# A change to a kernel

A Trainium2 kernel in Tile. Each change is traced through the code before it is run; then its result is given, and at the end why.

## The inputs

From the reference program:

~~~python
D_MODEL = 1024
BATCH = 1
SEQ = 1024
DEPTH = 1
HEAD_DIM = 64
BLK = 128
A_GROUPS = ((128, 1), (512, 4), (2048, 16))
A_HEADS = 4
B_Q_HEADS = 8
B_KV_HEADS = 2
B_WINDOW = 128
C_HEADS = 4
N_BRANCH = 3
NUM_BUCKETS = 32
MAX_DISTANCE = max(w for w, _ in A_GROUPS)
D_FF = 4 * D_MODEL
CONV_WIDTH = 3
EPS = 1e-6
A_WIDTH = A_HEADS * HEAD_DIM
B_WIDTH = B_Q_HEADS * HEAD_DIM
C_WIDTH = C_HEADS * HEAD_DIM
B_GROUP = B_Q_HEADS // B_KV_HEADS
N_A_GROUP_HEADS = len(A_GROUPS) * A_HEADS
N_BIAS_HEADS = N_A_GROUP_HEADS + B_Q_HEADS
A_QKV_COLS = 3 * N_A_GROUP_HEADS * HEAD_DIM
B_Q_COLS = B_WIDTH
B_KV_COLS = 2 * B_KV_HEADS * HEAD_DIM
C_QKV_COLS = 3 * C_WIDTH
GATE_COLS = N_BRANCH * D_MODEL
OFF_B_Q = A_QKV_COLS
OFF_B_KV = OFF_B_Q + B_Q_COLS
OFF_C = OFF_B_KV + B_KV_COLS
OFF_GATE = OFF_C + C_QKV_COLS
IN_COLS = OFF_GATE + GATE_COLS
SCALE = HEAD_DIM ** -0.5
kernel_name = 'hybrid_dilated_swa_stickbreak_convffn'
_drawn_inputs = setup_inputs
def setup_inputs(seed: int = 0) -> dict:
    key = jax.random.key(seed)
    ks = jax.random.split(key, 17)
    def nrm(k, shape, scale):
        return jax.random.normal(k, shape, jnp.float32) * scale
    def gain(k):
        return 1.0 + nrm(k, (DEPTH, D_MODEL), 0.1)
    return {
        'x': nrm(ks[0], (BATCH, SEQ, D_MODEL), 1.0),
        'rel_bias': nrm(ks[1], (NUM_BUCKETS, N_BIAS_HEADS), 0.5),
        'attn_pre_norm': gain(ks[2]),
        'w_in': nrm(ks[3], (DEPTH, D_MODEL, IN_COLS), D_MODEL ** -0.5),
        'b_gate': nrm(ks[4], (DEPTH, N_BRANCH, D_MODEL), 0.1),
        'sinks': nrm(ks[5], (DEPTH, B_Q_HEADS), 0.5),
        'w_br_a': nrm(ks[6], (DEPTH, A_WIDTH, D_MODEL), A_WIDTH ** -0.5),
        'w_br_b': nrm(ks[7], (DEPTH, B_WIDTH, D_MODEL), B_WIDTH ** -0.5),
        'w_br_c': nrm(ks[8], (DEPTH, C_WIDTH, D_MODEL), C_WIDTH ** -0.5),
        'w_out': nrm(ks[9], (DEPTH, D_MODEL, D_MODEL), D_MODEL ** -0.5),
        'attn_post_norm': gain(ks[10]),
        'ffn_pre_norm': gain(ks[11]),
        'w_up': nrm(ks[12], (DEPTH, D_MODEL, 2 * D_FF), D_MODEL ** -0.5),
        'conv_w': nrm(ks[13], (DEPTH, CONV_WIDTH, 2 * D_FF), CONV_WIDTH ** -0.5),
        'conv_b': nrm(ks[14], (DEPTH, 2 * D_FF), 0.02),
        'w_down': nrm(ks[15], (DEPTH, D_FF, D_MODEL), D_FF ** -0.5),
        'ffn_post_norm': gain(ks[16]),
    }
def setup_inputs(seed=0):
    import zlib
    import numpy as np
    out = dict(_drawn_inputs(seed))
    spreads = {}
    factors = {'sinks': 8.0, 'conv_b': 3.48}
    for name, (base, spread) in spreads.items():
        noise = np.random.default_rng([zlib.crc32(name.encode()), seed]).standard_normal(out[name].shape)
        drawn = base * np.exp(spread * noise) if base else spread * noise
        out[name] = __import__('jax').numpy.asarray(drawn.astype(out[name].dtype))
    for name, factor in factors.items():
        out[name] = (out[name] * factor).astype(out[name].dtype)
    return out
~~~

## The kernel

This version passes the check below. Parts that the changes do not touch are left out, as marked.

~~~python
import math
from contextlib import ExitStack
import numpy as np
import concourse.bass as bass
import concourse.tile as tile
from concourse import mybir
from concourse._compat import with_exitstack
F32 = mybir.dt.float32
F32R = mybir.dt.float32r
BF16 = mybir.dt.bfloat16
AF = mybir.ActivationFunctionType
ALU = mybir.AluOpType
PSUM = bass.MemoryType.PSUM
DRAM = bass.MemoryType.DRAM
P = 128
T = 1024
D = 1024
KT = D // P
DFF = 4096
NB = T // P
EPS = 1e-6
SCALE = 0.125
# ... lines 23 to 30 left out
C_NEG, C_L, C_NL, C_ID, C_SEL = 0, 128, 256, 384, 512
NQK = 21
# ... lines 33 to 61 left out
def decoder_kernel(ctx, tc, x, rel_bias, attn_pre, w_in, b_gate, sinks, w_br_a, w_br_b, w_br_c,
# ... lines 63 to 68 left out
    const = ctx.enter_context(tc.tile_pool(name="const", bufs=1))
    mb = ExitStack()
    mbuf = mb.enter_context(tc.tile_pool(name="mbuf", bufs=1))
    scratch = ctx.enter_context(tc.tile_pool(name="scratch", bufs=1, space=DRAM))
# ... lines 73 to 75 left out
    ident = const.tile([P, P], F32, name="ident")
# ... lines 77 to 81 left out
    qk_d = scratch.tile([NQK, 2, P, T], F32, name="qk_d")
    v_d = scratch.tile([9, P, NB, P], F32, name="v_d")
# ... lines 84 to 86 left out
    def dram_bc(v):
        return bass.AP(v.tensor, v.offset, [[0, P], [1, v.shape[-1]]])
    def rstd_of(pool, ss, tag):
        ms = pool.tile([P, 1], F32, tag=tag + "m", name="ms", bufs=4)
        nc.vector.tensor_scalar(ms, ss, 1.0 / D, EPS, op0=ALU.mult, op1=ALU.add)
        rs = pool.tile([P, 1], F32, tag=tag + "r", name="rs", bufs=4)
        nc.gpsimd.tensor_tensor(rs, ms, half[:, 0:1], op=ALU.pow)
        return rs
    def split(hi, lo, src, scale=1.0):
        nc.scalar.activation(hi, src, AF.Copy, scale=scale)
# ... lines 97 to 100 left out
    def sub(o, a, b):
        nc.vector.tensor_tensor(o, a, b, op=ALU.subtract)
    def add(o, a, b):
        nc.vector.tensor_tensor(o, a, b, op=ALU.add)
    PASSES = ((0, 0), (0, 1), (1, 0))
    def mm3_steps(ps, st, mv, nk, start=True, stop=True, **kw):
# ... lines 107 to 113 left out
        for _ in mm3_steps(*args, **kw):
            pass
    def tok(n):
        return slice(512 * n, 512 * n + 512)
# ... lines 118 to 154 left out
    class Strassen:
# ... lines 156 to 158 left out
        def mv(self, name):
# ... lines 160 to 163 left out
        def weights(self):
            if len(self.raw) == len(self.got):
                self.load()
            self.got.append(weights_first(self.raw[len(self.got)]))
        def rest(self, f):
            weights_rest(self.wb, self.w, self.pairs[f][1], self.got[f], f == 0)
        def first(self):
# ... lines 171 to 173 left out
            mm3(a, W["P1"], self.mv("11"), 4)
            mm3(b, W["P2"], self.mv("21"), 4)
            self.begun.append((a, b))
        def products(self, f, ug, uv):
            W, (a, b) = self.got[f], self.begun[f]
            nc.scalar.copy(ug[:, tok(0)], a)
            add(ug[:, tok(0)], ug[:, tok(0)], b)
            mm3(a, W["P6"], self.mv("T2"), 4, **CH)
            nc.scalar.copy(ug[:, tok(1)], a)
            c = self.bank_b("st_c")
            mm3(c, W["P5"], self.mv("T1"), 4)
            nc.scalar.copy(uv[:, tok(1)], c)
            mm3(a, W["P7"], self.mv("T3"), 4, **CH)
            add(uv[:, tok(1)], uv[:, tok(1)], a)
            mm3(c, W["P3"], self.mv("22"), 4, **CH)
            add(ug[:, tok(1)], ug[:, tok(1)], c)
            mm3(a, W["P4"], self.mv("T4"), 4, **CH)
            nc.scalar.copy(uv[:, tok(0)], a)
        def products_begin(self, f, ug, uv):
            W, (a, b) = self.got[f], self.begun[f]
            c, d = self.bank_b("st_c"), self.bank_d("st_d")
            mm3(c, W["P5"], self.mv("T1"), 4)
            mm3(d, W["P3"], self.mv("22"), 4)
            nc.scalar.copy(ug[:, tok(0)], a)
            add(ug[:, tok(0)], ug[:, tok(0)], b)
            mm3(a, W["P6"], self.mv("T2"), 4, **CH)
            nc.scalar.copy(ug[:, tok(1)], a)
            add(ug[:, tok(1)], ug[:, tok(1)], c)
            add(ug[:, tok(1)], ug[:, tok(1)], d)
            nc.scalar.copy(uv[:, tok(1)], c)
            mm3(a, W["P7"], self.mv("T3"), 4, **CH)
            add(uv[:, tok(1)], uv[:, tok(1)], a)
            mm3(a, W["P4"], self.mv("T4"), 4, **CH)
            nc.scalar.copy(uv[:, tok(0)], a)
        def run(self, ubuf, last=None):
            n = len(self.pairs)
            for f in range(n):
# ... lines 211 to 216 left out
                if f + 2 < n:
                    self.weights()
# ... lines 219 to 221 left out
    def operand(S, hbuf, name):
        pool, tag = {"T2": (hbuf, "HA"), "T1": (hbuf, "HB"), "T3": (hbuf, "HC"),
                     "T4": (mbuf, "WP"), "22": (mbuf, "M1")}[name]
        S.B[name] = pool.tile([P, 2, 4, 512], F32R, tag=tag, name="b" + name)
    def operand_build(S, hfs, ks, cols):
        f11, f21 = hfs[0][:, ks, cols], hfs[0][:, slice(4 + ks.start, 4 + ks.stop), cols]
        f12, f22 = hfs[1][:, ks, cols], hfs[1][:, slice(4 + ks.start, 4 + ks.stop), cols]
        def put_b(name, src):
            split(S.B[name][:, 0, ks, cols], S.B[name][:, 1, ks, cols], src)
        def t1():
            nc.gpsimd.tensor_tensor(f11, f12, f11, op=ALU.subtract)
            put_b("T1", f11)
        def t23():
            nc.gpsimd.tensor_tensor(f12, f22, f12, op=ALU.subtract)
            put_b("22", f22)
            sub(f11, f22, f11)
            put_b("T2", f11)
            put_b("T3", f12)
        def t4():
            sub(f21, f21, f11)
            put_b("T4", f21)
        return t1, t23, t4
    p1a = ExitStack()
    hbuf = p1a.enter_context(tc.tile_pool(name="hbuf", bufs=1))
# ... lines 246 to 260 stand in the diff
    pairs = [(QA + 2 * g + p, KA + 2 * g + p) for p in range(2) for g in range(3)]
    pairs += [(QB, QB + 1), (QB + 2, QB + 3), (QC, KC), (QC + 1, KC + 1)]
    pairs += [(VA + 2 * g, VA + 2 * g + 1) for g in range(3)] + [(VC, VC + 1), (KB, VB)]
    pairs += [(GT + 2 * i, GT + 2 * i + 1) for i in range(12)]
    proj = Strassen(w_in, pairs, lambda name: pse.tile([P, 512], F32, tag="e", name=name), bank_z)
    proj.wb = wb
    xts = [(hbuf if n == 0 else mbuf).tile([P, 4, D], F32, tag="HA" if n == 0 else "WP", name=f"x{n}") for n in range(2)]
    xts = [xts[tt // 4][:, tt % 4, :] for tt in range(NB)]
    for tt in range(NB):
# ... lines 270 to 275 left out
    ps = bank_z("ps_g0")
    nc.tensor.transpose(ps[:, :KT], grow, ident[:KT, :KT])
# ... lines 278 to 280 left out
    hfs = [mbuf.tile([P, KT, 512], F32, tag=t, name=f"hf{n}") for n, t in enumerate(("HD", "M0"))]
    def rms(tt):
        ss = wb.tile([P, 1], F32, tag="ss", name="ss", bufs=8)
        nc.scalar.activation(junk[:, tt % 2], xts[tt], AF.Square, accum_out=ss)
        rs = rstd_of(wb, ss, "a")
        nc.vector.tensor_scalar(xts[tt], xts[tt], rs, None, op0=ALU.mult)
    def to_channels(grp, k):
        ps = bank_z("ps_xT")
        for i in range(4):
            nc.tensor.transpose(ps[:, i * P : i * P + P], xts[4 * grp + i][:, k * P : k * P + P], ident)
        nc.scalar.activation(hfs[grp][:, k, :], ps, AF.Copy, scale=g_attn[:, k : k + 1])
    for tt in range(4):
        rms(tt)
    proj.weights()
# ... lines 295 to 301 left out
    proj.weights()
# ... lines 303 to 305 left out
    builds = [operand_build(proj, hfs, slice(k, k + 1), slice(0, 512)) for k in range(4)]
# ... lines 307 to 316 left out
    ubuf = mbuf.tile([P, 2, 2, T], F32, tag="M0", name="ubuf")
# ... lines 318 to 320 left out
    def init_vectors():
        buf = mbuf.tile([P, 4096], F32, tag="HD", name="ibuf")
# ... lines 323 to 338 left out
        for s in range(4):
            h0, nh = 4 * s, (4 if s < 3 else 8)
            ps = bank_z("ps_rv")
# ... lines 342 to 356 left out
    QK = [c for pr in pairs for c in pr if c < GT and not (VA <= c < VA + 6 or c == VB or c >= VC)]
    VS = [c for pr in pairs for c in pr if VA <= c < VA + 6 or c == VB or VC <= c < GT]
    hst = {}
    def keep_qk(c, u, r):
        dil = dil_of(c)
        scale = SCALE if QA <= c < KA or QB <= c < KB or QC <= c < KC else 1.0
        hi, lo = (hst["b"][:, r, part, :] for part in range(2))
# ... lines 364 to 366 left out
        nc.scalar.activation(res(hi.bitcast(F32R)), src, AF.Copy, scale=scale)
        if scale == 1.0:
            nc.vector.tensor_tensor(res(lo.bitcast(F32R)), src, res(hi), op=ALU.subtract)
        else:
            nc.vector.scalar_tensor_tensor(res(lo.bitcast(F32R)), src, scale, res(hi), op0=ALU.mult, op1=ALU.subtract)
        nc.gpsimd.dma_start(qk_d[QK.index(c)].rearrange("a p t -> p a t"), hst["b"][:, r])
    def keep_v(c, u, r):
        dil = dil_of(c)
        if T // dil < P:
            by_r = hst["b"][:, r, 1, :]
            nc.scalar.copy(by_r.rearrange("p (r l) -> p r l", r=dil), by_residue(u, dil))
            u, dil = by_r, 1
        v = hst["b"][:, r, 0, :].rearrange("p (i c) -> p i c", i=NB)
        for n in range(2):
            ps = bank_z("ps_v")
            for i in range(4):
                b = 4 * n + i
                r, l = divmod(b * P, T // dil)
                t0 = dil * l + r
                nc.tensor.transpose(ps[:, i * P : i * P + P], u[:, t0 : t0 + dil * (P - 1) + 1 : dil], ident)
            nc.vector.tensor_copy(v[:, 4 * n : 4 * n + 4, :], ps.rearrange("p (i c) -> p i c", i=4))
        nc.gpsimd.dma_start(v_d[VS.index(c)], v)
    def keep(f, us):
        if f in (0, 14):
            hst["b"] = mbuf.tile([P, 2, 2, T], F32, tag="HD", name="hst")
        for r in range(2):
            c, u = pairs[f][r], us[r]
            if c in QK:
                keep_qk(c, u, r)
            elif c in VS:
                keep_v(c, u, r)
            else:
                i = c - GT
                hst["sig"] = nc.scalar.activation(u, u, AF.Sigmoid, bias=bg[:, i : i + 1])
                nc.gpsimd.dma_start(gate_d[i], u)
        if f == 13:
            init_vectors()
    ph1, pr1 = ExitStack(), ExitStack()
    units_up = []
# ... lines 406 to 412 stand in the diff
        off = rep_d.offset + h0 * P * 384 + (255 if own_only else 127)
        nc.sync.dma_start(b[:, :, :w], bass.AP(rep_d.tensor, off, [[383, P], [P * 384, 2], [1, w]]))
        if own_only:
            nc.vector.memset(b[64:128, :, 0:64], NEG)
        return b
    HR = (slice(0, 64), slice(64, 128))
    own_rows = HR
# ... lines 420 to 432 stand in the diff
    def load_k(pool, u, c, heads=(0, 1)):
        u["k"], u["kl"] = [], pool.tile([P, T], F32R, tag="kl", name="kl")
        for hh in range(2):
            if hh == 0 or heads[0] != heads[1]:
                t = pool.tile([P, T], F32R, tag=f"k{hh}", name=f"k{hh}")
                fill_k(t, c, heads[hh])
            u["k"].append(t)
            load_rows(u["kl"][HR[hh]], qk_d[QK.index(c), 1, HR[heads[hh]]])
    def load_v(pool, u, c):
        u["v"] = pool.tile([P, NB, P], F32, tag="v", name="v")
        nc.sync.dma_start(u["v"], v_d[VS.index(c)])
    def load_A(p, g):
        def go(pool, u):
            if "bias" not in u:
                u["bias"] = bias_pair(4 * g + 2 * p, g == 2)
            load_q(pool, u, QA + 2 * g + p)
            load_k(pool, u, KA + 2 * g + p)
            load_v(pool, u, VA + 2 * g + p)
        return go
    def load_B(p):
        def go(pool, u):
            u["bias"] = bias_pair(12 + 2 * p, False)
            load_q(pool, u, QB + p)
            load_k(pool, u, KB, (p // 2, p // 2))
# ... lines 457 to 481 stand in the diff
    psb.close()
# ... lines 483 to 499 stand in the diff
    nc.vector.tensor_copy(tri, cst[:, : 2 * P].rearrange("p (a b) -> p a b", a=2))
    Lm, NLm = tri[:, 0, :], tri[:, 1, :]
    csel = ap.tile([P, 512], F32, tag="s", name="csel", bufs=3)
    nc.sync.dma_start(csel[:64, : 3 * P], consts[:64, C_SEL : C_SEL + 3 * P])
    sel = units_up[0].tile([64, 3, P], F32R, name="sel")
    nc.vector.tensor_copy(sel, csel[:64, : 3 * P].rearrange("p (a b) -> p a b", a=3))
    zeros = units_up[0].tile([P, 512], BF16, name="zeros")
    nc.vector.memset(zeros, 0.0)
    wT = sm.tile([64, 512], F32R, name="wT", bufs=1)
    nc.vector.tensor_copy(wT, zeros[:64])
    o_hl = {}
    def open_o(br, tag, half=0):
        t = mbuf.tile([P, 2, 2, T], F32R, tag=tag, name="o_hl")
        for k in range(2):
            for n in range(2):
# ... lines 515 to 598 stand in the diff
                    i, w = i0 + b, ws[b]
                    mm_qk(z[:, b, :w], hh, q, k, (q, k, kl), slice(i * P, i * P + P), slice((i + 1) * P - w, (i + 1) * P))
                s = ap.tile([P, 2, 2 * P], F32, tag="s", name="s_ab", bufs=3)
                for b in range(2):
                    w = ws[b]
                    boff = 2 * P - w if banded else 0
# ... lines 605 to 613 stand in the diff
            for hh in range(2):
                ps = psd.tile([P, 4, P], F32, tag="d", name="ps_pT")
                slots = [(b, c) for b in range(2) for c in range(ws[b] // P)]
                for n, (b, c) in enumerate(slots):
                    nc.tensor.transpose(ps[:, n, :], prs[hh][:, b, c * P : c * P + P], ident)
                pT = ap.tile([P, 4, P], F32, tag="pT", name="pT")
                nc.vector.tensor_copy(pT[:, : len(slots), :], ps[:, : len(slots), :])
                out_.append(pT)
            return slots, out_
        def values(i0, ws, slots, pTs, o):
            for n, (b, c) in enumerate(slots):
                i, nch = i0 + b, ws[b] // P
                for hh in range(2):
                    nc.tensor.matmul(o[HR[hh], (i % 4) * P : (i % 4) * P + P],
                                     v[:, i - (nch - 1) + c, vcol(hh) : vcol(hh) + 64], pTs[hh][:, n, :],
                                     start=(c == 0), stop=(c == nch - 1))
        live = scores(0)
        yield
        for n in range(4):
            i0 = 2 * n
            nxt = scores(i0 + 2) if n < 3 else None
            yield
# ... lines 636 to 658 stand in the diff
                return
            nr, nl = dil // 2, 512 // dil
            for m in range(2):
                nc.scalar.copy(num[m].rearrange("p (l r) -> p r l", r=dil)[:, n * nr : n * nr + nr, :],
                               o.rearrange("p (r l) -> p r l", r=nr)[:, :, m * nl : m * nl + nl])
# ... lines 664 to 670 stand in the diff
                for r in range(4):
                    nc.gpsimd.dma_start(sd.rearrange("(b a r) s -> r a b s", b=2, r=4)[r],
                                        st[:, 2 * r : 2 * r + 2].rearrange("a b h s -> a b (h s)"))
            else:
                for rr in range(2):
                    nc.gpsimd.dma_start(sd.rearrange("(l i r) s -> r l i s", i=8, r=2)[rr],
# ... lines 677 to 683 stand in the diff
        nc.vector.tensor_tensor(mn, stats[0][:, :, :, 0], stats[1][:, :, :, 0], op=ALU.min)
        nc.vector.tensor_tensor(mn, mn, stats[2][:, :, :, 0], op=ALU.min)
        cg = sm.tile([P, NB, 3, 2], F32, tag="cg", name="cg")
        den = sm.tile([P, NB, 2], F32, tag="den", name="den")
        tmp = sm.tile([P, NB, 2], F32, tag="tmp", name="tmp")
        for g in range(3):
            nc.vector.tensor_tensor(cg[:, :, g, :], mn, stats[g][:, :, :, 0], op=ALU.subtract)
        nc.scalar.activation(cg, cg, AF.Exp)
        for g in range(3):
            d = den if g == 0 else tmp
            nc.vector.tensor_tensor(d, cg[:, :, g, :], stats[g][:, :, :, 1], op=ALU.mult)
            if g > 0:
                nc.vector.tensor_tensor(den, den, tmp, op=ALU.add)
        nc.vector.reciprocal(den, den)
        for g in range(3):
            nc.vector.tensor_tensor(cg[:, :, g, :], cg[:, :, g, :], den, op=ALU.mult)
        yield
        for n in range(2):
            ps = psd.tile([P, 512], F32, tag="d", name="ps_w")
            for i in range(4):
                nc.tensor.transpose(ps[:6, i * P : i * P + P], cg[:, 4 * n + i].rearrange("a g h -> a (g h)"), ident)
            nc.scalar.copy(wT[0:6], ps[:6])
            nc.vector.tensor_tensor(wT[32:38], ps[:6], wT[0:6].bitcast(F32), op=ALU.subtract)
            yield
            ob = ap.tile([P, 512], F32, tag="ob", name="ob", bufs=1)
            for g in range(3):
                pw = psd.tile([P, 512], F32, tag="d", name="pw")
                nc.tensor.matmul(pw, sel[:, g, :], wT, start=True, stop=True)
                if g == 0:
                    nc.vector.tensor_tensor(ob, pw, nums[g][n], op=ALU.mult)
                else:
                    nc.vector.tensor_tensor(nums[g][n], pw, nums[g][n], op=ALU.mult)
                    nc.vector.tensor_tensor(ob, ob, nums[g][n], op=ALU.add)
            put_o(0, p, n, ob)
            yield
    def att_B(p, u):
        kv = p // 2
# ... lines 721 to 744 stand in the diff
    def branch(br, wb, nk, bank, pool, first):
        for d in range(KT):
            raw = wa.tile([P, KT, P], F32, tag="raw", name="wb_raw")[:, :nk]
            nc.sync.dma_start(raw, wb[0][:, d * P : d * P + P].rearrange("(k p) c -> p k c", p=P))
            gates = [pool.tile([P, 512], F32, tag="ab", name="gate", bufs=4) for _ in range(2)]
            for n in range(2):
                nc.sync.dma_start(gates[n], gate_d[br * KT + d, :, tok(n)])
            w = wa.tile([P, 2, 4, P], F32R, tag="hl", name="wb_hl", bufs=4)
            split(w[:, 0, :nk], w[:, 1, :nk], raw)
            for n in range(2):
                pb = bank("ps_b")
                yield from mm3_steps(pb, lambda part, k: w[:, part, k, :],
                                     lambda part, k: o_hl[br, k, n][part], nk)
                dst, gate = merged[n][:, d, :], gates[n]
                if first:
                    nc.vector.tensor_tensor(dst, pb, gate, op=ALU.mult)
                else:
                    nc.vector.tensor_tensor(gate, pb, gate, op=ALU.mult)
# ... lines 763 to 778 stand in the diff
                loads[n + 1](units_up[(n + 1) % 2], states[n + 1])
            side = sides.get(n, iter(()))
            for m, _ in enumerate(atts[n](states[n])):
                if m >= 1:
                    next(side, None)
                yield
# ... lines 785 to 810 stand in the diff
        pass
    ph1.close()
    ps1.close()
    psx.close()
    pr1.close()
    px2 = ExitStack()
    gp = px2.enter_context(tc.tile_pool(name="gp", bufs=4, side="right"))
    pse = ctx.enter_context(tc.tile_pool(name="pse2", bufs=5, space=PSUM))
    def bank_e(name):
        return pse.tile([P, 512], F32, tag="e", name=name)
    hbuf = mb.enter_context(tc.tile_pool(name="hbuf2", bufs=1))
    HT = ("HA", "HB", "HC")
    wo_t = {}
    def load_wo(pool, tag, kp):
        t = pool.tile([P, 2, 2, D], F32R, tag=tag, name=f"wo{kp}")
        for k in range(2):
# ... lines 827 to 831 left out
            yield
        wo_t[kp] = t
    def all_wo():
        for kp in range(1, 4):
            yield from load_wo(hbuf, HT[kp - 1], kp)
    wo = all_wo()
    for n, _ in enumerate(branch(1, w_br_b, 4, bank_d, gp, False)):
        if n % 8 == 7:
            next(wo, None)
    for _ in wo:
        pass
    for _ in load_wo(mbuf, "WP", 0):
        pass
    px2.close()
    b0x = ExitStack()
    b0 = b0x.enter_context(tc.tile_pool(name="b02", bufs=1, side="right"))
# ... lines 848 to 851 left out
    yp = p3.enter_context(tc.tile_pool(name="yp", bufs=2))
    gpost = yp.tile([P, D], F32, name="gpost", bufs=1)
    nc.gpsimd.dma_start(gpost, dram_bc(attn_post))
    gpre = yp.tile([P, D], F32, name="gpre", bufs=1)
    nc.gpsimd.dma_start(gpre, dram_bc(ffn_pre))
    hfs = []
    def out_proj(tt):
        n, i = tt // 4, tt % 4
        cols = slice(i * P, i * P + P)
        m_hl = []
        for kh in range(2):
            t = yp.tile([P, 2, 4, P], F32R, tag="mhl", name="m_hl", bufs=3)
            split(t[:, 0], t[:, 1], merged[n][:, 4 * kh : 4 * kh + 4, cols])
            m_hl.append(t)
        ys = [bank_e("ps_y") for _ in range(2)]
        for c in range(2):
            ks = (2, 3, 4, 5, 6, 7, 0, 1)
            mm3(ys[c], lambda part, k: m_hl[ks[k] // 4][:, part, ks[k] % 4, :],
                lambda part, k: wo_t[ks[k] // 2][:, ks[k] % 2, part, tok(c)], KT)
        return ys
    def residual(tt, ys):
        n, i = tt // 4, tt % 4
        cols = slice(i * P, i * P + P)
        if i == 0:
            hfs.append(mbuf.tile([P, KT, 512], F32, tag="HD" if n == 0 else "M0", name=f"hf{n}"))
# ... lines 877 to 879 left out
        ss = yp.tile([P, 2], F32, tag="ss", name="ss3", bufs=4)
# ... lines 881 to 884 left out
        rs = rstd_of(yp, ss[:, 0:1], "b")
# ... lines 886 to 890 left out
        nc.scalar.activation(y, xt, AF.Square, accum_out=s2)
# ... lines 892 to 914 left out
    for cols in (slice(0, 384), slice(384, 512)):
        for go in operand_build(up, hfs, slice(0, 4), cols):
            go()
        if cols.start == 0:
            p3.close()
            up.wb = wbx.enter_context(tc.tile_pool(name="wb2", bufs=2))
            up.rest(0)
    ubuf = mbuf.tile([P, 2, 2, T], F32, tag="M0", name="ubuf")
    ybuf = mbuf.tile([P, 2, 2, T], F32, tag="HD", name="ybuf")
# ... lines 924 to 936 left out
    def open_p4a():
        b0x.close()
        p4ax.append(ctx.enter_context(tc.tile_pool(name="p4a", bufs=2, side="right")))
# ... lines 940 to 944 left out
    p4 = ctx.enter_context(tc.tile_pool(name="p4", bufs=2))
    NK = NF // 2
# ... lines 947 to 957 left out
    def down_product(banks, make, start, stagger=0):
# ... lines 959 to 966 left out
        for kk in range(0, NK, 2):
# ... lines 968 to 983 left out
        for _ in down_product(*args):
# ... lines 985 to 1012 left out
    def finish(n, m):
        rows = slice((4 * n + m) * P, (4 * n + m + 1) * P)
        parts = [yq[f"{n + 1}{c + 1}"][:, m, :] for c in range(2)]
        ss = p4.tile([P, 2], F32, tag="ss", name="ssf", bufs=4)
# ... lines 1017 to 1024 left out
        rs = rstd_of(p4, ss[:, 0:1], "f")
# ... lines 1026 to 1039 left out
    for n in "st":
        res.append(p4.tile([P, NK, 512], F32, name=n + "_res", bufs=1))
# ... lines 1042 to 1059 left out
        for _ in finish(0, m):
# ... lines 1061 to 1078 left out
def kernel(**inputs):
# ... lines 1080 to 1082 left out
    consts, onehot = shape_constants()
# ... lines 1084 to 1086 left out
    for name, a in feed.items():
        arrays[f"in_{name}_dram"] = a
        args.append(nc.dram_tensor(f"in_{name}_dram", a.shape, mybir.dt.from_np(a.dtype), kind="ExternalInput").ap())
    for i, (shape, dtype) in enumerate(_OUTS):
        args.append(nc.dram_tensor(f"out_{i}_dram", shape, mybir.dt.from_np(np.dtype(dtype)), kind="ExternalOutput").ap())
# ... lines 1092 to 1095 left out
~~~

## The check

Each version is built for the chip and then run in the instruction-level simulator with its race detector on. The run must end, and the outputs must be finite and agree with the reference within bounds. A version can fail by a data race, a semaphore race, a deadlock, NaN or inf, wrong values, a read of memory that it has not written, or a refusal by the build. The simulator fills memory that was never written with NaN and refuses most reads of bytes that still belong to an earlier tile. Tile gives a tile its slot at its first write; tiles of one tag take their slots in the order in which the code first writes them, while other ready work may be reordered; a deadlock over slots is found when the kernel is built.

## Change 1, to the kernel above

~~~diff
--- before.py
+++ after.py
@@ -246,15 +246,13 @@
     b0x = ExitStack()
     b0 = b0x.enter_context(tc.tile_pool(name="b0", bufs=1, side="right"))
     psx = ExitStack()
-    psz = psx.enter_context(tc.tile_pool(name="psz", bufs=1, space=PSUM))
+    psz = psx.enter_context(tc.tile_pool(name="psz", bufs=2, space=PSUM))
     psb = ExitStack()
     pse = psb.enter_context(tc.tile_pool(name="pse", bufs=3, space=PSUM))
     wbx = ExitStack()
     wb = wbx.enter_context(tc.tile_pool(name="wb", bufs=2))
-    zn = [0]
     def bank_z(name):
-        zn[0] += 1
-        return psz.tile([P, 512], F32, tag="zy"[zn[0] % 2], name=name)
+        return psz.tile([P, 512], F32, tag="z", name=name)
     QA, KA, VA = OFF_AQ // P, OFF_AK // P, OFF_AV // P
     QB, KB, VB = OFF_BQ // P, OFF_BK // P, OFF_BV // P
     QC, KC, VC, GT = OFF_CQ // P, OFF_CK // P, OFF_CV // P, OFF_G // P
@@ -406,7 +404,7 @@
     def open_first_unit():
         b0x.close()
         units_up.append(pr1.enter_context(tc.tile_pool(name="ua", bufs=1, side="right")))
-        first_unit["bias"] = bias_pair(0, False)
+        first_unit["bias"] = bias_pair(4, False)
     def bias_pair(h0, own_only):
         w = P if own_only else 2 * P
         b = units_up[0].tile([P, 2, 2 * P], F32, tag="bias", name="bias", bufs=2)
@@ -420,13 +418,13 @@
     other_rows = (HR[1], HR[0])
     def load_rows(dst, src):
         nc.sync.dma_start(dst.bitcast(F32), src)
-    def fill_q(ts, c):
+    def fill_q(ts, c, cols=slice(0, T)):
         for hh in range(2):
             for part, rs in enumerate((own_rows[hh], other_rows[hh])):
-                load_rows(ts[hh][rs], qk_d[QK.index(c), part, HR[hh]])
-    def fill_k(t, c, hh):
+                load_rows(ts[hh][rs, cols], qk_d[QK.index(c), part, HR[hh], cols])
+    def fill_k(t, c, hh, cols=slice(0, T)):
         for rs in HR:
-            load_rows(t[rs], qk_d[QK.index(c), 0, HR[hh]])
+            load_rows(t[rs, cols], qk_d[QK.index(c), 0, HR[hh], cols])
     def load_q(pool, u, c):
         u["q"] = [pool.tile([P, T], F32R, tag=f"q{hh}", name=f"q{hh}") for hh in range(2)]
         fill_q(u["q"], c)
@@ -457,25 +455,30 @@
             load_v(pool, u, VB)
         return go
     cu = {}
-    def load_C(p):
+    cu = {}
+    def load_C_qk(p, cols=slice(0, T)):
         if p == 0:
-            cu["qk"] = mbuf.tile([P, 4, T], F32R, tag="M0", name="c_qk")
-            cu["m"] = mbuf.tile([P, 4, T], F32, tag="M1", name="c_m")
-            cu["sp"] = mbuf.tile([P, 2, 2, 2, 512], F32R, tag="HD", name="c_sp")
-            cu["zs"] = cu["m"][:, 2:4].rearrange("p a (b t) -> p a b t", b=2)
-        u = {"q": [cu["qk"][:, hh] for hh in range(2)], "k": [cu["qk"][:, 2 + hh] for hh in range(2)],
-             "kl": ap.tile([P, T], F32R, tag="ckl", name="c_kl", bufs=1), "v": cu["m"][:, 1].rearrange("p (i c) -> p i c", i=NB)}
-        fill_q(u["q"], QC + p)
+            cu["qk"] = mbuf.tile([P, 4, T], F32R, tag="HD", name="c_qk")
+        fill_q([cu["qk"][:, hh] for hh in range(2)], QC + p, cols)
         for hh in range(2):
-            fill_k(u["k"][hh], KC + p, hh)
-            load_rows(u["kl"][HR[hh]], qk_d[QK.index(KC + p), 1, HR[hh]])
-        nc.sync.dma_start(u["v"], v_d[VS.index(VC + p)])
-        return u
+            fill_k(cu["qk"][:, 2 + hh], KC + p, hh, cols)
+    def load_C_rest(p, cols=slice(0, T)):
+        if p == 0:
+            cu["kl"] = mbuf.tile([P, 8, 512], F32R, tag="M0", name="c_kl")
+            cu["v"] = mbuf.tile([P, 8, 512], F32, tag="M1", name="c_v")
+        kl = cu["kl"][:, 6:8].rearrange("p a t -> p (a t)")
+        for hh in range(2):
+            load_rows(kl[HR[hh], cols], qk_d[QK.index(KC + p), 1, HR[hh], cols])
+        bl = slice(cols.start // P, cols.stop // P)
+        v = cu["v"][:, 6:8].rearrange("p a (i c) -> p (a i) c", c=P)
+        nc.sync.dma_start(v[:, bl], v_d[VS.index(VC + p), :, bl])
+        return dict(q=[cu["qk"][:, hh] for hh in range(2)], k=[cu["qk"][:, 2 + hh] for hh in range(2)], kl=kl, v=v)
     proj.post = keep
     first_unit = {}
     def last():
         open_first_unit()
-        load_A(0, 0)(units_up[0], first_unit)
+        load_A(0, 1)(units_up[0], first_unit)
+        load_C_qk(0)
     proj.run(ubuf, last)
     wbx.close()
     p1a.close()
@@ -483,17 +486,22 @@
     with tc.issue_after(hst["sig"].ins):
         nc.scalar.preload_act_table_set("natural_log_exp_and_others")
     ps1 = ExitStack()
-    pst = ps1.enter_context(tc.tile_pool(name="pst", bufs=2, space=PSUM))
     pso = ps1.enter_context(tc.tile_pool(name="pso", bufs=1, space=PSUM))
     ap = ph1.enter_context(tc.tile_pool(name="att", bufs=2))
     sm = ph1.enter_context(tc.tile_pool(name="small", bufs=2))
     units_up.append(ph1.enter_context(tc.tile_pool(name="ub", bufs=1)))
-    nsink = sm.tile([P, 8], F32, name="nsink", bufs=1)
-    psink = sm.tile([P, 8], F32, name="psink", bufs=1)
-    nc.sync.dma_start(psink, dram_bc(sinks))
-    nc.vector.tensor_scalar(nsink, psink, -1.0, None, op0=ALU.mult)
-    negd = units_up[0].tile([P, P], F32, name="negd")
-    nc.sync.dma_start(negd, consts[:, C_NEG : C_NEG + P])
+    sinks_row = sm.tile([P, 8], F32, name="sinks_row", bufs=1)
+    nc.sync.dma_start(sinks_row, dram_bc(sinks))
+    nsink = sm.tile([P, 8, 2], F32, name="nsink", bufs=1)
+    psink = sm.tile([P, 8, 2], F32, name="psink", bufs=1)
+    for b in range(2):
+        nc.vector.tensor_copy(psink[:, :, b], sinks_row)
+        nc.vector.tensor_scalar(nsink[:, :, b], sinks_row, -1.0, None, op0=ALU.mult)
+    negd = units_up[0].tile([P, 2, P], BF16, name="negd")
+    cneg = ap.tile([P, 512], F32, tag="s", name="cneg", bufs=3)
+    nc.sync.dma_start(cneg[:, :P], consts[:, C_NEG : C_NEG + P])
+    nc.vector.tensor_copy(negd[:, 0, :], ident)
+    nc.vector.tensor_copy(negd[:, 1, :], cneg[:, :P])
     cst = ap.tile([P, 512], F32, tag="s", name="cst", bufs=3)
     nc.sync.dma_start(cst[:, : 2 * P], consts[:, C_L : C_L + 2 * P])
     tri = units_up[0].tile([P, 2, P], F32R, name="tri")
@@ -515,84 +523,76 @@
                 o_hl[br, 2 * half + k, n] = [t[:, k, part, tok(n)] for part in range(2)]
     def put_o(br, k, n, src):
         split(*o_hl[br, k, n], src)
-    def mm_qk(z, hh, st, mv, low, ss, ms):
+    def mm_qk(z, hh, st, mv, low, ss, ms, stop=True):
         q, k, kl, r = *low, HR[hh]
         nc.tensor.matmul(z, st[hh][:, ss], mv[hh][:, ms], start=True, stop=False)
         a, b = (q[hh], kl) if st is q else (kl, q[hh])
-        nc.tensor.matmul(z, a[r, ss], b[r, ms], start=False, stop=True)
+        nc.tensor.matmul(z, a[r, ss], b[r, ms], start=False, stop=stop)
     def att_C(p, u):
         q, k, kl, v = u["q"], u["k"], u["kl"], u["v"]
-        steps = [(qh, j) for qh in range(2) for j in range(4 * qh + 3, -1, -1)]
-        banks, live = {}, {}
-        def logits(qh, j):
-            diag = j >= 4 * qh
-            c0 = P * (j - 4 * qh) if diag else 0
-            w = 512 - c0
-            out_ = []
-            par = steps.index((qh, j)) % 2
+        steps = [(c, j) for c in range(4) for j in range(2 * c + 1, -1, -1)]
+        banks = {}
+        def two(t):
+            return t.rearrange("p (h t) -> p h t", h=2)
+        def logits(n):
+            c, j = steps[n]
+            c0 = P if j == 2 * c + 1 else 0
+            z = two(bank_z("z_c"))
             for hh in range(2):
-                z = psz.tile([P, 512], F32, tag="z", name="z_c")
-                mm_qk(z[:, :w], hh, k, q, (q, k, kl), slice(j * P, j * P + P),
-                      slice(512 * qh + c0, 512 * qh + 512))
-                zs = cu["zs"][:, par, hh]
-                d0 = 0
-                if diag:
-                    nc.vector.tensor_tensor(zs[:, :P], z[:, :P], negd, op=ALU.add)
-                    d0 = P
-                if w > d0:
-                    nc.vector.tensor_copy(zs[:, d0:w], z[:, d0:w])
-                ab = ap.tile([P, 512], F32, tag="ab", name="ab", bufs=4)
-                nc.scalar.activation(ab[:, :w], zs[:, :w], AF.Abs)
-                nc.scalar.activation(ab[:, :w], ab[:, :w], AF.Exp, scale=-1.0)
-                nc.scalar.activation(ab[:, :w], ab[:, :w], AF.Ln, bias=1.0)
-                nc.vector.scalar_tensor_tensor(ab[:, :w], zs[:, :w], 0.0, ab[:, :w], op0=ALU.max, op1=ALU.add)
-                parts = [cu["sp"][:, par, hh, n] for n in range(2)]
-                nc.gpsimd.tensor_copy(parts[0][:, :w], ab[:, :w])
-                nc.gpsimd.tensor_tensor(parts[1][:, :w], ab[:, :w], parts[0][:, :w].bitcast(F32), op=ALU.subtract)
-                out_.append((zs, parts))
-            return c0, w, out_
-        def weights(qh, j, c0, w, items):
-            if j == 4 * qh + 3:
-                o = pso.tile([P, 512], F32, tag="o", name="o_c")
-                nc.tensor.matmul(o, zeros[:, :P], zeros, start=True, stop=False)
-                cums = [pst.tile([P, 512], F32, tag="t", name="cum") for _ in range(2)]
-                for cum in cums:
-                    nc.tensor.matmul(cum, zeros[:, :P], zeros, start=True, stop=True)
-                banks[qh] = (o, cums)
-            o, cums = banks[qh]
+                mm_qk(z[:, hh, c0:], hh, k, q, (q, k, kl), slice(j * P, j * P + P),
+                      slice(256 * c + c0, 256 * c + 256), j < 2 * c)
+                if j >= 2 * c:
+                    nc.tensor.matmul(z[:, hh, c0 : c0 + P], negd[:, 0, :], negd[:, 1, :], start=False, stop=True)
+            ab = two(ap.tile([P, 512], F32, tag="ab", name="ab", bufs=4))[:, :, c0:]
+            sp = [two(cu["kl"][:, 2 * (n % 3) + part])[:, :, c0:] for part in range(2)]
+            z, zs = z[:, :, c0:], two(cu["v"][:, n % 3])[:, :, c0:]
+            nc.vector.tensor_copy(zs, z)
+            z = zs
+            nc.scalar.activation(ab, z, AF.Abs)
+            nc.scalar.activation(ab, ab, AF.Exp, scale=-1.0)
+            nc.scalar.activation(ab, ab, AF.Ln, bias=1.0)
+            nc.vector.scalar_tensor_tensor(ab, z, 0.0, ab, op0=ALU.max, op1=ALU.add)
+            nc.scalar.activation(sp[0], ab, AF.Copy)
+            nc.gpsimd.tensor_tensor(sp[1], ab, sp[0].bitcast(F32), op=ALU.subtract)
+            return c, j, c0, z, sp
+        def weights(n, c, j, c0, z, sp):
+            if j == 2 * c + 1:
+                banks["o"] = pso.tile([P, 512], F32, tag="o", name="o_c")
+                nc.tensor.matmul(banks["o"], zeros[:, :P], zeros, start=True, stop=False)
+                banks["cum"] = two(pso.tile([P, 512], F32, tag="cum", name="cum"))
+                nc.tensor.matmul(banks["cum"], zeros[:, :P], zeros, start=True, stop=True)
+            cum, w = banks["cum"][:, :, c0:], z
+            for part in sp:
+                nc.tensor.matmul(cum, Lm, part, start=False, stop=True, skip_group_check=True)
+            sub(w, z, cum)
+            nc.scalar.activation(w, w, AF.Exp)
+            return w
+        def carry(n, c, j, c0, z, sp, w):
+            o, cum = banks["o"], banks["cum"][:, :, c0:]
+            if j > 0:
+                for part in sp:
+                    nc.tensor.matmul(cum, NLm, part, start=False, stop=True, skip_group_check=True)
             for hh in range(2):
-                zs, parts = items[hh]
-                for part in parts:
-                    nc.tensor.matmul(cums[hh][:, c0:], Lm, part[:, :w], start=False, stop=True, skip_group_check=True)
-                nc.vector.tensor_tensor(zs[:, :w], zs[:, :w], cums[hh][:, c0:], op=ALU.subtract)
-                nc.scalar.activation(zs[:, :w], zs[:, :w], AF.Exp)
-        def carry(qh, j, c0, w, items):
-            o, cums = banks[qh]
-            if j > 0:
-                for hh in range(2):
-                    for part in items[hh][1]:
-                        nc.tensor.matmul(cums[hh][:, c0:], NLm, part[:, :w], start=False, stop=True, skip_group_check=True)
-            for hh in range(2):
-                nc.tensor.matmul(o[HR[hh], c0:], v[:, j, HR[hh]], items[hh][0][:, :w], start=False, stop=(j == 0))
+                nc.tensor.matmul(o[HR[hh], c0:256], v[:, j, HR[hh]], w[:, hh], start=False, stop=(j == 0))
             if j == 0:
-                ob = ap.tile([P, 512], F32, tag="oc", name="oc", bufs=4)
-                nc.scalar.copy(ob, o)
-                o_c.append((p, qh, ob))
-        live = logits(*steps[0])
+                if c % 2 == 0:
+                    o_c.append((p, c // 2, ap.tile([P, 512], F32, tag="oc", name="oc", bufs=4)))
+                nc.scalar.copy(o_c[-1][2][:, 256 * (c % 2) : 256 * (c % 2) + 256], o[:, :256])
+        live = logits(0)
         yield
-        for n, st in enumerate(steps):
-            nxt = logits(*steps[n + 1]) if n + 1 < len(steps) else None
+        for n in range(len(steps)):
+            nxt = logits(n + 1) if n + 1 < len(steps) else None
             yield
-            weights(*st, *live)
+            w = weights(n, *live)
             yield
-            carry(*st, *live)
+            carry(n, *live, w)
             live = nxt
     o_c = []
     def att_AB(u, vcol, bias, banded, own, negm, soften, done):
         q, k, kl, v = u["q"], u["k"], u["kl"], u["v"]
         def scores(i0):
             ws = [P if own(i) else 2 * P for i in (i0, i0 + 1)]
-            prs = []
+            ss = []
             for hh in range(2):
                 z = psd.tile([P, 2, 2 * P], F32, tag="d", name="z_ab")
                 for b in range(2):
@@ -605,9 +605,9 @@
                     nc.vector.tensor_tensor_reduce(
                         out=s[:, b, :w], in0=z[:, b, :w], in1=bias[:, hh, boff : boff + w], scale=-1.0,
                         scalar=3.0e38, op0=ALU.add, op1=ALU.min, accum_out=negm(hh, i0 + b))
-                pr = ap.tile([P, 2, 2 * P], F32, tag="e", name="pr", bufs=4)
-                soften(hh, i0, s, pr, ws)
-                prs.append(pr)
+                ss.append(s)
+            prs = [ap.tile([P, 2, 2 * P], F32, tag="e", name="pr", bufs=4) for _ in range(2)]
+            soften(i0, ss, prs, ws)
             return ws, prs
         def transposed(ws, prs):
             out_ = []
@@ -636,23 +636,23 @@
             slots, pTs = transposed(*live)
             yield
             if n % 2 == 0:
-                o = psz.tile([P, 512], F32, tag="y", name="o_ab")
+                o = pso.tile([P, 512], F32, tag="oab", name="o_ab")
             values(i0, live[0], slots, pTs, o)
             if n % 2 == 1:
                 done(n // 2, o)
             live = nxt
-    a_state = {0: ([], []), 1: ([], [])}
+    a_state = {0: ({}, {}), 1: ({}, {})}
     def att_A(p, g, u):
         dil = A_DIL[g]
         stats, nums = a_state[p]
         bias = u["bias"]
         num = [ap.tile([P, 512], F32, tag="x", name="num", bufs=8) for _ in range(2)]
         st = sm.tile([P, NB, 2, 2], F32, tag="st", name="st", bufs=4)
-        def soften(hh, i0, s, pr, ws):
-            for b in range(2):
-                w = ws[b]
-                nc.scalar.activation(pr[:, b, :w], s[:, b, :w], AF.Exp, scale=-1.0,
-                                     bias=st[:, i0 + b, hh, 0:1], accum_out=st[:, i0 + b, hh, 1:2])
+        def soften(i0, ss, prs, ws):
+            for hh in range(2):
+                for b, w in enumerate(ws):
+                    nc.scalar.activation(prs[hh][:, b, :w], ss[hh][:, b, :w], AF.Exp, scale=-1.0,
+                                         bias=st[:, i0 + b, hh, 0:1], accum_out=st[:, i0 + b, hh, 1:2])
         def done(n, o):
             if g == 0:
                 nc.scalar.copy(num[n], o)
@@ -664,7 +664,7 @@
         yield from att_AB(u, lambda hh: 64 * hh, bias, g != 2,
                           lambda i: g == 2 or (g == 1 and i % 2 == 0) or i == 0,
                           lambda hh, i: st[:, i, hh, 0:1], soften, done)
-        nums.append(num)
+        nums[g] = num
         if g > 0:
             sd = scratch.tile([T, 4], F32, name=f"sd{p}{g}")
             if g == 1:
@@ -677,7 +677,7 @@
                                         st[64 * rr : 64 * rr + 64].rearrange("l i h s -> l i (h s)"))
             st = sm.tile([P, NB, 2, 2], F32, tag="stn", name="stn")
             nc.gpsimd.dma_start(st.rearrange("a i h s -> a i (h s)"), sd.rearrange("(i a) s -> a i s", a=P))
-        stats.append(st)
+        stats[g] = st
     def combine(p):
         stats, nums = a_state[p]
         mn = sm.tile([P, NB, 2], F32, tag="mn", name="mn")
@@ -721,24 +721,26 @@
         bias = u["bias"]
         nms = {}
         def negm(hh, i):
-            if i % 2 == 0:
-                nms[hh] = sm.tile([P, 2], F32, tag="nm", name="nm", bufs=4)
-            return nms[hh][:, i % 2 : i % 2 + 1]
-        def soften(hh, i0, s, pr, ws):
-            h, nm = 2 * p + hh, nms[hh]
-            nc.vector.tensor_scalar(nm, nm, nsink[:, h : h + 1], None, op0=ALU.min)
-            es = sm.tile([P, 2], F32, tag="es", name="es", bufs=4)
-            nc.scalar.activation(es, nm, AF.Exp, bias=psink[:, h : h + 1])
-            l = sm.tile([P, 2], F32, tag="l", name="l", bufs=4)
-            for b in range(2):
-                w = ws[b]
-                nc.scalar.activation(pr[:, b, :w], s[:, b, :w], AF.Exp, scale=-1.0,
-                                     bias=nm[:, b : b + 1], accum_out=l[:, b : b + 1])
-            nc.vector.tensor_tensor(l, l, es, op=ALU.add)
+            if hh == 0 and i % 2 == 0:
+                nms["n"] = sm.tile([P, 2, 2], F32, tag="nm", name="nm", bufs=4)
+            return nms["n"][:, hh, i % 2 : i % 2 + 1]
+        def soften(i0, ss, prs, ws):
+            nm, h = nms["n"], slice(2 * p, 2 * p + 2)
+            nc.vector.tensor_tensor(nm, nm, nsink[:, h], op=ALU.min)
+            es = sm.tile([P, 2, 2], F32, tag="es", name="es", bufs=4)
+            add(es, nm, psink[:, h])
+            nc.scalar.activation(es, es, AF.Exp)
+            l = sm.tile([P, 2, 2], F32, tag="l", name="l", bufs=4)
+            for hh in range(2):
+                for b, w in enumerate(ws):
+                    nc.scalar.activation(prs[hh][:, b, :w], ss[hh][:, b, :w], AF.Exp, scale=-1.0,
+                                         bias=nm[:, hh, b : b + 1], accum_out=l[:, hh, b : b + 1])
+            add(l, l, es)
             nc.vector.reciprocal(l, l)
-            for b in range(2):
-                w = ws[b]
-                nc.vector.tensor_scalar(pr[:, b, :w], pr[:, b, :w], l[:, b : b + 1], None, op0=ALU.mult)
+            for hh in range(2):
+                for b, w in enumerate(ws):
+                    pr = prs[hh][:, b, :w]
+                    nc.scalar.activation(pr, pr, AF.Copy, scale=l[:, hh, b : b + 1])
         yield from att_AB(u, lambda hh: 64 * kv, bias, True, lambda i: i == 0,
                           negm, soften, lambda n, o: put_o(1, p, n, o))
     merged = []
@@ -763,16 +765,17 @@
                     nc.gpsimd.tensor_tensor(dst, dst, gate, op=ALU.add)
     def bank_d(name):
         return psd.tile([P, 512], F32, tag="d", name=name)
-    def bank_c(name):
-        return pst.tile([P, 512], F32, tag="t", name=name)
     open_o(0, "WP")
     states = [first_unit] + [{} for _ in range(9)]
-    loads = [load_A(p, g) for p in range(2) for g in range(3)] + [load_B(p) for p in range(4)]
-    atts = [lambda u, p=p, g=g: att_A(p, g, u) for p in range(2) for g in range(3)]
+    loads = [load_A(p, g) for p in range(2) for g in (1, 2, 0)] + [load_B(p) for p in range(4)]
+    atts = [lambda u, p=p, g=g: att_A(p, g, u) for p in range(2) for g in (1, 2, 0)]
     atts += [lambda u, p=p: att_B(p, u) for p in range(4)]
     def stream_C():
-        for p in range(2):
-            yield from att_C(p, load_C(p))
+        yield from att_C(0, load_C_rest(0))
+        for n in range(2):
+            load_C_qk(1, tok(n))
+            u = load_C_rest(1, tok(n))
+        yield from att_C(1, u)
     def stream(units, sides):
         for n in units:
             if n + 1 < len(loads):
@@ -785,26 +788,29 @@
             for _ in side:
                 pass
     sc = stream_C()
-    for _ in stream(range(6), {3: combine(0)}):
-        next(sc, None)
+    next(sc)
+    late = {3: combine(0), 6: combine(1)}
+    for m, _ in enumerate(stream(range(6), late)):
+        for _ in range(2 if m > 1 else 1):
+            next(sc, None)
     for _ in sc:
-        pass
-    for _ in combine(1):
         pass
     merged += [mbuf.tile([P, KT, 512], F32, tag=f"M{n}", name=f"merged{n}") for n in range(2)]
     open_o(1, "HD")
-    for p, qh, ob in o_c:
-        o_hl[2, p, qh] = [ap.tile([P, 512], F32R, tag="x", name="oc_hl", bufs=8) for _ in range(2)]
-        put_o(2, p, qh, ob)
-    fill = branch(0, w_br_a, 2, bank_c, ap, True)
-    for m, _ in enumerate(stream(range(6, 8), {})):
-        for _ in range(2):
+    fill = iter(())
+    for m, _ in enumerate(stream(range(6, 8), late)):
+        if m == 6:
+            for p, qh, ob in o_c:
+                o_hl[2, p, qh] = [ap.tile([P, 512], F32R, tag="x", name="oc_hl", bufs=8) for _ in range(2)]
+                put_o(2, p, qh, ob)
+            fill = branch(0, w_br_a, 2, bank_z, ap, True)
+        for _ in range(3):
             next(fill, None)
     for _ in fill:
         pass
     open_o(1, "WP", 1)
-    fill = branch(2, w_br_c, 2, bank_c, ap, False)
-    for m, _ in enumerate(stream(range(8, 10), {})):
+    fill = branch(2, w_br_c, 2, bank_z, ap, False)
+    for m, _ in enumerate(stream(range(8, 10), late)):
         for _ in range(2):
             next(fill, None)
     for _ in fill:
~~~

### Trace

1. Hunks in order.
- `psz`: bufs 1 with tags z, y becomes bufs 2 with tag z; two banks either way.
- First unit becomes group 1: `bias_pair(4, False)`, `load_A(0, 1)`; `last` also calls `load_C_qk(0)`.
- `fill_q`, `fill_k` gain `cols`.
- `load_C` splits: `c_qk` on HD, `c_kl` [P,8,512] on M0, `c_v` [P,8,512] on M1.
- `pst` removed; `nsink`, `psink` become [P,8,2]; `negd` becomes bf16 [P,2,P] from `ident` and `cneg` (tag s).
- `mm_qk` gains `stop`.
- `att_C` rewritten: 256-query chunks, both heads in one z bank, mask by matmul, `pso` tags o and cum, ring `n % 3`.
- `att_AB`: `soften` called once for both heads; `o_ab` moves to `pso` tag oab.
- `a_state` becomes dicts; B's `soften` is batched; order of groups is (1, 2, 0).
- Driver: `combine(1)` becomes side 6, `o_c` split at m == 6, `branch` uses `bank_z`.

2. PSUM count during attention. Before: `psz` 2, `pst` 2, `pso` 1. After: `psz` 2, `pso` o, cum, oab 3. Both give 5; `psd` is opened in lines left out and is unchanged. No growth.

3. HD and M0 lifetimes. `c_qk` is [P,4,T] f32r, 16 KiB, equal to `hst`. It is first written in `last`, and needs the last `hst` released. Pair index: 6+4+5 = 15 pairs, f = 0..14, use `hst`; f = 15..26 are gates and never touch `hst["b"]`. The place where `run` calls `last` is left out; the same call does `load_A`, late in the run. `load_C_qk(0)` reads `qk_d` rows of pair 8, written by then. `c_kl` on M0 follows `ubuf`, written after `proj.run`. `open_o(1, "HD")` and `merged` come after `sc` is drained. No slot cycle shows.

4. Regions in `c_kl` and `c_v`. `kl` is slices 6:8, 1024 columns; `sp` uses slices `2*(n%3)+part`, 0..5. `v` is slices 6:8 viewed as 8 blocks of 128; `zs` uses 0..2. Disjoint. The p = 1 reload, `tok(0)` gives `bl` 0:4 and `tok(1)` gives 4:8, covers everything and is traced after the last p = 0 read, so it is a write after read within one tile.

5. z bank with two groups. Step 0: c = 0, j = 1, c0 = 128. hh = 0 writes columns 128:256 with `start=True`, adds the low part, then the mask matmul with `start=False`. hh = 1 then starts columns 384:512. The Trainium skill, PSUM page, states that a starting matmul clears the bits of the whole bank but not its data, and that matmuls complete in program order. Head 0's three matmuls precede head 1's start, so its sums stay. `stop` is `j < 2*c`: false on diagonal steps, where the mask matmul closes the group. For j = 2c, c0 = 0, the mask lands on 0:128, the queries of block j. For j = 2c+1 it lands on c0:c0+128. `ident.T @ cneg` is the mask itself, in bf16; rounding a large negative value changes nothing. `tensor_copy(zs, z)` reads only `c0:` of each half, all written.

6. Ring `n % 3`. `logits(n+1)` is traced before `weights(n)` and `carry(n)`, so two slots are live; slot n is rewritten by `logits(n+3)`, after `carry(n)`. Tag z has one user in this phase; each z is released by the copy to `zs`.

7. cum bank. The zero matmul writes all 512 columns with `start=True`, so every bit is set. Its output is `two(...)`, a contiguous [P,2,256] view, against a [P,512] moving operand: equal counts. `Lm` then adds onto `cum[:, :, c0:]` from a [P,2,128] or [P,2,256] f32r operand; the later dim steps within the partition. `sub(w, z, cum)` has one PSUM input. At j = 2c+1 only columns 128: accumulate; at j = 2c columns 0:128 start from zero. Descending j matches the old order. `NLm` is skipped at j = 0. The next chunk's cum tile waits for `sub` of j = 0, traced earlier.

8. o bank. The zero matmul opens all 128 partitions and 512 columns; `o[HR[hh], c0:256]` takes `w[:, hh]` of width 256 − c0. `stop` comes at j = 0 per head, as before, on a matmul that writes 0:256 only; columns 256:512 are never read. The copy reads `o[:, :256]` into half `c % 2` of the `oc` tile. Four `oc` tiles against bufs 4 fit. Entry c = 1 uses `o_c[-1]`, made at c = 0.

9. Yields. `att_C` has 2+4+6+8 = 20 steps, 41 yields, 82 for both. `att_AB` yields 1+4·2 = 9 per unit; 54 rounds give 1+2+104 pulls, so `sc` ends inside the stream, and the tail loop covers any rest.

10. Tag x, bufs 8. Nums: p = 0 takes 6, unit 3 takes 2. `combine(0)` finishes by `for _ in side` at the end of unit 3, before unit 4 writes its nums. After unit 5, six p = 1 nums are held. `combine(1)` is side 6: advanced at m ≥ 1 before each yield, so m = 1..5 run its five yields (1 + 2·2), the last after `put_o(0, 1, 1, ob)`; m = 6 ends it. At outer m = 6 all nums have been read, and eight `oc_hl` fit eight slots. `o_hl[0, k, n]` is written before `branch(0)` reads it. Sides 3 and 6 do not occur in `range(8, 10)`.

11. `combine(1)` beside unit 6 shares `psd` tag d. Each `ps_w` is read out before its yield, each `pw` within its segment; `z_ab` is released by its reduce. The same interleave with an `att_AB` unit holds no tag d tile across a yield, so no cycle forms over tag d whatever its bufs is.

12. Tags s, st, stn. Two `s_ab` are now live before `soften`, bufs 3: the next `scores` takes slot three, then waits for an Exp traced earlier. `cneg`, `cst`, `csel` are three, each copied at once. stn has bufs 2: g = 1, 2 of p = 0 are held to `combine(0)`. Unit 3 is now p = 1, g = 1 and writes a third stn at its end. `combine(0)` reads `stats` only before its first yield, run at m = 1 of unit 3, so the slots are free. p = 1 holds two until `combine(1)`. st bufs 4: only g = 0 is held long.

13. Bias. `first_unit` bias 4 equals `4*1 + 2*0`, with `own_only` false. Dicts are keyed by g, so `combine` is independent of order.

14. B softmax. `nm[:, hh, b]` meets `nsink[:, 2p+hh, b]`, both b copies written. exp(nm + sink) equals the old biased Exp. `negm(0, i0)` comes first and opens the tile. Copy with a pointer scale already appears in `to_channels`, and each `l` element is written by `accum_out` before `add`. `nc.scalar.activation(sp[0], ...)` writes f32r as `split` does.

15. SBUF. `ckl` (4 KiB) leaves `att`; `negd` stays 512 B; M0, M1, HD keep 16 KiB. No growth.

16. No certain fault appears. The riskiest access is the second group in the z bank, closed by the mask matmul with `stop=True` preceding head 1's start, followed by the 3-D cum matmuls and the eight `oc_hl` slots, closed by `if m == 6`. The version should pass.

Verdict before the run: it passes the check (chance of passing: 66 in 100).

### Result

The version failed with a data race.

~~~text
PsumBankConflict: PSUM bank conflict (core 0): PE WRITE(z_c_4071) and the earlier PE WRITE(z_c_4071) both use PSUM bank 4, partitions 0-31, and nothing orders them: the earlier instruction is PE instruction #2438 and engine PE is only synchronized with PE instructions through #2437. PSUM collision: two Tensor Engine matmuls from different row tiles (stationary operands at SBUF partitions 0 and 64, tiling mode 64x128) write the same PSUM bank quadrant (partitions 0-127 and 0-127) without ordering. The PE array runs different row tiles of one tiling mode concurrently; on trn2 this is NRT error 1004 (PSUM_COLLISION) at 4 or more fp32 columns per matmul and silently wrong sums at 1-2 columns.
Prior Instruction I-4073 :  PE Matmult wait:S[DMAHW4_49]>=208 out=[dt.float32@z_c_4071_set+128:[[512, 128], [1, 128]]] in=[dt.float32r@c_qk_3943_set+128:[[4096, 64], [1, 128]], dt.float32r@c_kl_4066_set+3200:[[4096, 64], [1, 128]]] start_tensor_calc=False stop_tensor_calc=False tile_size=(64, 128) tile_position=(0, 0) 
Current Instruction I-4076 :  PE Matmult wait:S[DMAHW5_49]>=208 out=[dt.float32@z_c_4071_set+384:[[512, 128], [1, 128]]] in=[dt.float32r@c_qk_3943_set+263296:[[4096, 64], [1, 128]], dt.float32r@c_kl_4066_set+265344:[[4096, 64], [1, 128]]] start_tensor_calc=False stop_tensor_calc=False tile_size=(64, 128) tile_position=(64, 0) 
~~~

## Trying a fix

The message names two writes to `z_c_4071` in bank 4: prior I-4073 at column 128, tile_position (0, 0), and current I-4076 at column 384, tile_position (64, 0), both of tile_size (64, 128). They are the two heads' low products: in `mm_qk` the 64-row slice `r` is `HR[hh]`, so head 0 and head 1 use different row tiles. The line `z = two(bank_z("z_c"))` set this off by putting both heads in one bank; formerly each head took its own tile. The mask and head 1's first matmul stand between them, yet the detector credits them with no ordering. A repair must separate the banks or order the writes. Both `psz` slots can serve, one per head, at no further PSUM cost. `z_ab` is already one tile per head; the `cum` and `o_c` matmuls contract over all 128 rows.

~~~diff
--- before.py
+++ after.py
@@ -538,14 +538,14 @@
             c, j = steps[n]
             c0 = P if j == 2 * c + 1 else 0
-            z = two(bank_z("z_c"))
+            zs = two(cu["v"][:, n % 3])[:, :, c0:]
             for hh in range(2):
-                mm_qk(z[:, hh, c0:], hh, k, q, (q, k, kl), slice(j * P, j * P + P),
+                z = bank_z("z_c")
+                mm_qk(z[:, c0:256], hh, k, q, (q, k, kl), slice(j * P, j * P + P),
                       slice(256 * c + c0, 256 * c + 256), j < 2 * c)
                 if j >= 2 * c:
-                    nc.tensor.matmul(z[:, hh, c0 : c0 + P], negd[:, 0, :], negd[:, 1, :], start=False, stop=True)
+                    nc.tensor.matmul(z[:, c0 : c0 + P], negd[:, 0, :], negd[:, 1, :], start=False, stop=True)
+                nc.vector.tensor_copy(zs[:, hh], z[:, c0:256])
             ab = two(ap.tile([P, 512], F32, tag="ab", name="ab", bufs=4))[:, :, c0:]
             sp = [two(cu["kl"][:, 2 * (n % 3) + part])[:, :, c0:] for part in range(2)]
-            z, zs = z[:, :, c0:], two(cu["v"][:, n % 3])[:, :, c0:]
-            nc.vector.tensor_copy(zs, z)
             z = zs
             nc.scalar.activation(ab, z, AF.Abs)
~~~

Each head's tile now receives low products from one row tile only, and a reused slot waits for the Vector copy that read the previous head's tile. The two copies write the same `zs` bytes as the old one, so later lines are unchanged. Tag z keeps two slots, and each tile is released before `weights`. The remaining risk is a fault behind this one, such as the rewritten driver's slot order. Chance of passing: 77 in 100.

The patched version passed the check.

The pass confirms that separate z banks clear the message and that no second fault shows in the simulator; the patched version was not run on a chip. The patch cures the fault. It gives up the shared z bank and lets one step fill both slots. Corrections: "A repair must separate the banks or order the writes": full-height low operands would also do. "the previous head's tile": with two slots, it is the same head's from the step before.

## Why change 1 failed

The deciding rule, given by the message and by the Trainium skill, PSUM page: different row tiles of one tiling mode must not write one bank quadrant at the same time, and software must order them. Queue order alone is not such an ordering.

Before the change each head had its own `z_c` tile in a one-slot tag, so head 1 waited for head 0's readers.

An overlap harms a chip (error 1004). Whether the full-array matmuls issued between the pair prevent it there is open; it was not run.

The trace in hindsight. Step 5 visited the place and closed it on the wrong rule: "Head 0's three matmuls precede head 1's start, so its sums stay." It checked only the written-bits and passed over the 64-row matmul with "adds the low part". It took completion in program order as enough for any two TensorE writes into one bank. The PSUM page that it cited also warns that writes from different row tiles of one tiling mode into one bank quadrant collide.

The printed code showed the case. `HR = (slice(0, 64), slice(64, 128))` and `a[r, ss], b[r, ms]` give two row tiles, and the diff moved the z allocation out of `for hh in range(2)`. The patched version moves it back in.

Step 16 named the right access as the riskiest, but the mask matmul with `stop=True` closes a group and adds no wait. It also runs only when `j >= 2 * c`. The counts in steps 3, 9 and 10 hold on recount.

To carry over. When a change merges two matmul outputs into one PSUM tile, check the start partition and row count of every stationary operand that writes it. Where operands of fewer than 128 rows lie in different row tiles of one tiling mode and their outputs share a 32-partition quadrant of a bank, they need separate banks or quadrants, one row tile, a wait or an explicit drain, or full-height operands, whatever the start and stop flags say.
